# A change to a kernel

A Trainium2 kernel in Tile. Each change is traced through the code before it is run; then its result is given, and at the end why.

## The inputs

From the reference program:

~~~python
D_MODEL = 2048
BATCH = 1
SEQ = 256
DEPTH = 1
D_MIX = D_MODEL
HEAD_DIM = 64
NSA_HEADS = 16
NSA_KV_GROUPS = 2
NSA_REP = NSA_HEADS // NSA_KV_GROUPS
NSA_WIDTH = NSA_HEADS * HEAD_DIM
KV_WIDTH = NSA_KV_GROUPS * HEAD_DIM
CMP_BLOCK = 32
CMP_STRIDE = 16
CMP_HIDDEN = 256
SEL_BLOCK = 64
SEL_TOPK = 16
WINDOW = 512
Q_BLOCK = 128
FORCED_SCORE = 1.0e4
SSM_WIDTH = D_MIX - NSA_WIDTH
SSM_HEADDIM = 64
SSM_HEADS = SSM_WIDTH // SSM_HEADDIM
SSM_GROUPS = 4
SSM_REP = SSM_HEADS // SSM_GROUPS
SSM_STATE = 128
CONV_WIDTH = 4
CHUNK = 256
XBC_WIDTH = SSM_WIDTH + 2 * SSM_GROUPS * SSM_STATE
ROPE_THETA = 500000.0
ROT_DIM = HEAD_DIM // 4
N_EXPERT_GROUPS = 4
EXPERTS_PER_GROUP = 8
N_EXPERTS = N_EXPERT_GROUPS * EXPERTS_PER_GROUP
EXPERT_TOPK = 2
D_EXPERT = 512
MOE_BLOCK = 128
DEEPNORM_ALPHA = (2 * DEPTH) ** 0.25
DEEPNORM_BETA = (8 * DEPTH) ** -0.25
NORM_EPS = 1e-5
PROJ_WIDTHS = (NSA_WIDTH, 6 * KV_WIDTH, 3 * NSA_HEADS, SSM_WIDTH, XBC_WIDTH, SSM_HEADS)
~~~

The reference program's inputs, by name, type and shape:

~~~text
x: float32 [1, 256, 2048]
positions: int32 [1, 256]
w_in: float32 [1, 2048, 4928]
cmp_k_pe: float32 [1, 32, 64]
cmp_k_w1: float32 [1, 2048, 256]
cmp_k_b1: float32 [1, 256]
cmp_k_w2: float32 [1, 256, 64]
cmp_v_pe: float32 [1, 32, 64]
cmp_v_w1: float32 [1, 2048, 256]
cmp_v_b1: float32 [1, 256]
cmp_v_w2: float32 [1, 256, 64]
conv_w: float32 [1, 4, 1, 2048]
conv_b: float32 [1, 2048]
dt_bias: float32 [1, 16]
a_log: float32 [1, 16]
d_skip: float32 [1, 16]
ssm_norm_w: float32 [1, 1024]
w_out: float32 [1, 2048, 2048]
ln1_g: float32 [1, 2048]
ln1_b: float32 [1, 2048]
w_router_group: float32 [1, 2048, 4]
b_router_group: float32 [1, 4]
w_router_expert: float32 [1, 2048, 32]
b_router_expert: float32 [1, 32]
w_gate: float32 [1, 32, 2048, 512]
w_up: float32 [1, 32, 2048, 512]
w_down: float32 [1, 32, 512, 2048]
ln2_g: float32 [1, 2048]
ln2_b: float32 [1, 2048]
~~~

## The kernel

This version passes the check below. Parts that the changes do not touch are left out, as marked.

~~~python
import math
from contextlib import ExitStack
import numpy as np
import concourse.bass as bass
import concourse.tile as tile
from concourse import mybir
from concourse._compat import with_exitstack
F32 = mybir.dt.float32
F32R = mybir.dt.float32r
BF16 = mybir.dt.bfloat16
I32 = mybir.dt.int32
AF = mybir.ActivationFunctionType
OP = mybir.AluOpType
X = mybir.AxisListType.X
PSUM = bass.MemoryType.PSUM
P = 128
T = 256
D = 2048
KT = D // P
NEG = -1.0e30
ALPHA = 2.0 ** 0.25
EPS = 1e-5
TINY = float(np.finfo(np.float32).tiny)
INV_FREQ = (np.float32(500000.0) ** (-np.arange(0, 16, 2, dtype=np.float32) / np.float32(16))).astype(np.float32)
TWO_PI_1 = 6.28125
TWO_PI_2 = float(np.float32(2 * math.pi - 6.28125))
TWO_PI_3 = float(np.float32(2 * math.pi - 6.28125 - float(np.float32(2 * math.pi - 6.28125))))
MAGIC = 12582912.0
NE = 32
CAP = 64
FE = 512
NBLK = 7
RAW = (0, 1, 2, 3)
SPLIT = ((4, 5), (6, 7), (8, 9))
XT_HI, XT_LO = (10, 11), (12, 13)
QS = (14, 15)
KS = 16
YN_HI, YN_LO = 17, 18
XBC = (19, 20)
XTOK = (19, 20)
EARLY, CMP = 16, 19
CW1 = ((14, 15), (17, 18))
KHL, QHL = 20, (17, 20)
DXS, U2, ZS = 14, 15, 16
YS_HI, YS_LO = 10, 11
ACC = (12, 13)
HP = (10, 11)
RT = 19
XGS = 19
RING = (20, 14, 16, 15, 21, 22, 23, 17, 18, 0, 1, 2, 3, 8, 9, 4, 5, 6, 7) + ACC
WORK = 23
CHUNKS = ["a", "kv", "q0", "q1", "x0", "x1", "x2", "x3", "z0", "z1"]
COLUMNS = [("conv_w", 64), ("conv_b", 16), ("ssm_norm_w", 8), ("cmp_k_b1", 2), ("cmp_v_b1", 2),
           ("cmp_k_pe", 16), ("cmp_v_pe", 16), ("ln1_g", 16), ("ln1_b", 16)]
def bcast_rows(ap, n=P):
    return bass.AP(tensor=ap.tensor, offset=ap.offset, ap=[[0, n]] + [list(d) for d in ap.ap])
@with_exitstack
def block_kernel(ctx: ExitStack, tc: tile.TileContext, I: dict, out: bass.AP):
    nc = tc.nc
    pe, dve, act, pool = nc.tensor, nc.vector, nc.scalar, nc.gpsimd
    consts = ctx.enter_context(tc.tile_pool(name="consts", bufs=1))
    big = ctx.enter_context(tc.tile_pool(name="big", bufs=1))
    ps = ctx.enter_context(tc.tile_pool(name="ps", bufs=1, space=PSUM))
    ctx.enter_context(tc.manual_schedule())
    BANKS = {"acc": 3, "s": 2, "t": 2, "o": 1}
    def bank(tag, name, dt=F32):
        return ps.tile([P, 512], dt, name=name, tag=tag, bufs=BANKS[tag])
    extra = {}
    def slot(i, name, dt=F32):
        if i > 20:
            return extra[0].tile([P, 2048], dt, name=name, tag=f"s{i}")
        return big.tile([P, 2048], dt, name=name, tag=f"s{i}")
    def f(ap):
        return ap.bitcast(F32)
    x_raw = [slot(XTOK[h], f"xraw{h}") for h in range(2)]
    def load_x(c):
        nc.sync.dma_start(x_raw[c // 2][:, 1024 * (c % 2):1024 * (c % 2) + 1024], I["x_t"][c])
    early = slot(EARLY, "early")
    ident = consts.tile([P, P], F32, name="ident")
    dve.memset(ident, 1.0)
    pool.affine_select(ident, ident, pattern=[[1, P]], compare_op=OP.is_equal, fill=0.0, base=0,
                       channel_multiplier=-1)
    fctx = ExitStack()
    fr = fctx.enter_context(tc.tile_pool(name="front", bufs=1))
    wk = fctx.enter_context(tc.tile_pool(name="fwork", bufs=2))
    pos_i = fr.tile([P, 2], I32, name="pos_i")
    nc.scalar.dma_start(pos_i, I["positions"][0].rearrange("(a p) -> p a", p=P))
    posc_i = fr.tile([16, 1], I32, name="posc_i")
    dve.memset(posc_i, 0)
    pa = I["positions"]
    nc.scalar.dma_start(posc_i[0:15, :], bass.AP(tensor=pa.tensor, offset=pa.offset + 31, ap=[[16, 15], [1, 1]]))
    heads = fr.tile([P, 48], F32, name="heads")
    dtb, nega, dsk = [heads[:, 16 * j:16 * j + 16] for j in range(3)]
    columns = fr.tile([P, 284], F32, name="columns")
    pcol, cw2v = columns[:, :156], columns[:, 156:].rearrange("p (k c) -> p k c", k=2)
    off, at = {}, 0
    for n, r in COLUMNS:
        off[n] = at
        at += r
    def load_small():
        nc.scalar.dma_start(heads, bcast_rows(I["heads"]))
        nc.scalar.dma_start(columns, I["columns"])
    def load_small2():
        nc.sync.dma_start(ln1.rearrange("p j k -> p (j k)"), I["ln1_pk"])
    identb = fr.tile([P, P], BF16, name="identb")
    identr = fr.tile([P, P], F32R, name="identr")
    maskb = fr.tile([P, P], BF16, name="maskb")
    dve.memset(maskb, 0.0)
    pool.affine_select(maskb, maskb, pattern=[[-1, P]], compare_op=OP.is_ge, fill=NEG, base=0,
                       channel_multiplier=1)
    sel = early[:, 1568:1696].rearrange("p (j c) -> p j c", j=2)
    dve.memset(sel, 1.0)
    for j in range(2):
        pool.affine_select(sel[:, j], sel[:, j], pattern=[[-2, 64]], compare_op=OP.is_equal, fill=0.0, base=-j,
                           channel_multiplier=1)
    tri = fr.tile([P, T], F32, name="tri")
    dve.memset(tri, 1.0)
    pool.affine_select(tri, tri, pattern=[[1, T]], compare_op=OP.is_ge, fill=0.0, base=0,
                       channel_multiplier=-1)
    cm01 = fr.tile([P, 2, 16], F32, name="cm01")
    dve.memset(cm01, 1.0)
    pool.affine_select(cm01, cm01, pattern=[[P, 2], [-16, 16]], compare_op=OP.is_ge, fill=0.0, base=-31,
                       channel_multiplier=1)
    blockm = fr.tile([P, 8], F32, name="blockm")
    dve.memset(blockm, 1.0)
    pool.affine_select(blockm, blockm, pattern=[[-16, 8]], compare_op=OP.is_ge, fill=0.0, base=0,
                       channel_multiplier=1)
    pool.affine_select(blockm, blockm, pattern=[[16, 8]], compare_op=OP.is_ge, fill=0.0, base=15,
                       channel_multiplier=-1)
    oh2 = early[:64, 1408:1440].rearrange("p (j c) -> p j c", j=2)
    dve.memset(oh2, 1.0)
    for j in range(2):
        pool.affine_select(oh2[:, j], oh2[:, j], pattern=[[-1, 16]], compare_op=OP.is_equal, fill=0.0, base=-32 * j,
                           channel_multiplier=1)
    psel2 = early[:, 1280:1408].rearrange("p (j v c) -> p j v c", j=2, v=2)
    dve.memset(psel2, 1.0)
    for j in range(2):
        pool.affine_select(psel2[:, j], psel2[:, j], pattern=[[-64, 2], [-1, 32]], compare_op=OP.is_equal, fill=0.0,
                           base=-32 * j, channel_multiplier=1)
    psel = early[:, 1696:1760].rearrange("p (v c) -> p v c", v=2)
    dve.tensor_add(psel, psel2[:, 0], psel2[:, 1])
    ones = consts.tile([P, P], F32, name="ones")
    dve.memset(ones, 1.0)
    onesb = consts.tile([P, P], BF16, name="onesb")
    dve.memset(onesb, 1.0)
    strictb = consts.tile([P, P], BF16, name="strictb")
    dve.memset(strictb, 1.0)
    pool.affine_select(strictb, strictb, pattern=[[1, P]], compare_op=OP.is_gt, fill=0.0, base=0,
                       channel_multiplier=-1)
    epsc = consts.tile([P, 1], F32, name="epsc")
    dve.memset(epsc, EPS)
    slots = consts.tile([P, P], F32, name="slots")
    pool.iota(slots, pattern=[[1, P]], base=1, channel_multiplier=0, allow_small_or_imprecise_dtypes=True)
    desc = consts.tile([P, NE], F32, name="desc")
    pool.iota(desc, pattern=[[-1, NE]], base=NE, channel_multiplier=0, allow_small_or_imprecise_dtypes=True)
    bi = consts.tile([P, 8], F32, name="bi")
    pool.iota(bi, pattern=[[1, 8]], base=0, channel_multiplier=0, allow_small_or_imprecise_dtypes=True)
    ln1 = consts.tile([P, 2, KT], F32, name="ln1")
    dve.tensor_copy(identb, ident)
    dve.tensor_copy(identr, ident)
    cmneg = fr.tile([P, 2, 16], F32, name="cmneg")
    dve.tensor_scalar(cmneg, cm01, -1.0, -NEG, op0=OP.add, op1=OP.mult)
    ohr = fr.tile([64, 16], F32R, name="ohr")
    dve.tensor_add(ohr, oh2[:, 0], oh2[:, 1])
    pieces = [(n, 320 if n == "a" else 512, k4) for n in CHUNKS for k4 in range(4)]
    pieces += [(f"o{h}{c}", 512, 2 * h + k4) for h in range(2) for c in range(4) for k4 in range(2)]
    NP = len(pieces)
    raws, splits = {}, {}
    def load(i):
        if i >= NP:
            return
        n, w, k4 = pieces[i]
        t = slot(RAW[i % 4], f"raw{i}")[:, :4 * w]
        nc.sync.dma_start(t, I["w_a"][i] if n == "a" else I["w_dense"][i - 4])
        raws[i] = t.rearrange("p (k c) -> p k c", k=4)
    def split(i, half=None):
        if i >= NP:
            return
        n, w, k4 = pieces[i]
        if half != 1:
            hi = slot(SPLIT[i % 3][0], "w_hi", F32R).rearrange("p (k c) -> p k c", k=4)
            lo = slot(SPLIT[i % 3][1], "w_lo", F32R).rearrange("p (k c) -> p k c", k=4)
            splits[i] = hi, lo
        hi, lo = splits[i]
        for eng, ks in ((dve, slice(0, 2)), (pool if i > 3 else dve, slice(2, 4)))[0 if half is None else half:None if half is None else half + 1]:
# ... lines 186 to 195 left out
    def split_x(c):
        raw = x_raw[c // 2].rearrange("p (k t) -> p k t", t=T)
        for j in range(2):
            k = slice(4 * (c % 2) + 2 * j, 4 * (c % 2) + 2 * j + 2)
            hi = xh[c // 2][:, k]
            act.copy(hi, raw[:, k])
            dve.tensor_tensor(xl[c // 2][:, k], raw[:, k], f(hi), op=OP.subtract)
    cw1 = []
    def load_cw1(j):
        kv, h = j // 2, j % 2
        if h == 0:
            cw1.append([])
        t = slot(CW1[kv][h], "cw1")
        nc.sync.dma_start(t, I["cmp_w1"][j])
        cw1[kv].append(t.rearrange("p (k c) -> p k c", c=256))
    cs = fr.tile([P, 2, 2, 8], F32, name="cs")
    csc = fr.tile([16, 1, 2, 8], F32, name="csc")
    def rope_table(tab, pos, n, cols, name):
        pf = fr.tile([n, cols, 1], F32, name=name + "_pf")
        dve.tensor_copy(pf[:, :, 0], pos)
        ang = wk.tile([n, cols, 2, 8], F32, name=name + "_ang", tag="qrt")
        for j in range(8):
            dve.tensor_scalar(ang[:, :, :, j], pf.to_broadcast([n, cols, 2]), float(INV_FREQ[j]), None, op0=OP.mult)
        k = wk.tile([n, cols, 2, 8], F32, name=name + "_k", tag="qrs")
# ... lines 220 to 230 left out
    def rope(dst, src, cos, sin, tmp):
        x1, x2 = src[..., 0:8], src[..., 8:16]
        dve.tensor_mul(tmp[..., 0:8], x2, sin)
        dve.tensor_mul(tmp[..., 8:16], x1, sin)
        dve.tensor_mul(dst[..., 0:8], x1, cos)
        dve.tensor_mul(dst[..., 8:16], x2, cos)
        dve.tensor_sub(dst[..., 0:8], dst[..., 0:8], tmp[..., 0:8])
        dve.tensor_add(dst[..., 8:16], dst[..., 8:16], tmp[..., 8:16])
    pacc = {}
    yh, yl = {}, {}
    def xk(tl, kt):
        return tl[kt // 8][:, kt % 8]
    def mm(i):
# ... lines 244 to 251 left out
        if n[0] in "xz":
            for j in range(4):
# ... lines 254 to 257 left out
                for k in range(4):
                    kt = 4 * k4 + k
                    pe.matmul(dst, hi[:, k, s], xk(xh, kt), start=(first and k == 0 and j % 2 == 0), stop=False,
                              skip_group_check=True)
                    pe.matmul(dst, hi[:, k, s], xk(xl, kt), start=False, stop=False, skip_group_check=True)
                    pe.matmul(dst, lo[:, k, s], xk(xh, kt), start=False, stop=(last and k == 3),
                              skip_group_check=True)
        else:
# ... lines 266 to 268 left out
            for c, a in [(c, a) for c in cuts for a in range(2)]:
# ... lines 270 to 273 left out
                for k in range(4):
# ... lines 275 to 278 left out
                    else:
                        th, tl = xk(xh, kt)[:, s], xk(xl, kt)[:, s]
                    pe.matmul(dst, th, hi[:, k, c], start=(first and k == 0), stop=False, skip_group_check=True)
                    pe.matmul(dst, tl, hi[:, k, c], start=False, stop=False, skip_group_check=True)
                    pe.matmul(dst, th, lo[:, k, c], start=False, stop=(last and k == 3), skip_group_check=True)
                if i == NP - 1:
                    final_sums(c, a, pb[a][:, c])
        if last and i < NP - 1:
            evac(n, 1, pacc.pop(n)[1])
    def half_done(i, n, last):
        split(i + 2, 1)
        if last and i < NP - 1:
            evac(n, 0, pacc[n][0])
        for fn, args in mid.get(i, []):
            fn(*args)
    cmp_ = {}
    gates = fr.tile([P, 2, 16, 3], F32, name="gates")
    dt = fr.tile([P, 2, 16], F32, name="dt")
    v_sb = fr.tile([P, 2, 2, P], F32, name="v_sb")
# ... lines 298 to 300 left out
    acc = {}
    stats = consts.tile([P, 2, 8, 6], F32, name="stats")
    def conv(q4, b, p):
        cw0, cb0 = off["conv_w"], off["conv_b"]
        col = lambda r, ct: pcol[:, r + ct:r + ct + 1]
        cts = [4 * q4 + 2 * b + j for j in range(2)]
        src = [p[:, j * T:(j + 1) * T] for j in range(2)]
        dst = [xbc[q4 // 2][:, ct % 8] for ct in cts]
        for j in range(2):
            act.activation(dst[j], src[j], AF.Identity, scale=col(cw0 + 48, cts[j]), bias=col(cb0, cts[j]))
        for s in (1, 2, 3):
            for j in range(2):
                dve.scalar_tensor_tensor(dst[j][:, s:], src[j][:, :T - s], col(cw0 + 16 * (3 - s), cts[j]),
                                         dst[j][:, s:], op0=OP.mult, op1=OP.add)
    def evac_q(n, a, pq):
        p = pq.rearrange("p (h d) -> p h d", d=64)
        if a == 0:
            qhl[n] = slot(QHL[int(n[1])], "qhl", F32R).rearrange("p (a h u d) -> p a h u d", a=2, h=8, u=2)
        qr = wk.tile([P, 8, 64], F32, name="qr", tag="w2")
        act.activation(qr, p, AF.Copy, scale=0.125)
        tmp = wk.tile([P, 8, 16], F32, name="qrt")
        src = wk.tile([P, 8, 16], F32, name="qrs")
        dve.tensor_scalar(src, p[:, :, 0:16], 0.125, None, op0=OP.mult)
        rope(qr, src, cs[:, a, 0:1, :].to_broadcast([P, 8, 8]), cs[:, a, 1:2, :].to_broadcast([P, 8, 8]), tmp)
        qrs[n, a] = qr
    def split_q(n, a):
        qr, qh = qrs.pop((n, a)), qhl[n][:, a]
        act.copy(qh[:, :, 0], qr)
        dve.tensor_tensor(qh[:, :, 1], qr, f(qh[:, :, 0]), op=OP.subtract)
    def evac(n, a, pb):
# ... lines 331 to 337 left out
        elif n == "kv":
# ... lines 339 to 342 left out
            kr = wk.tile([P, 2, 2, 64], F32, name="kr", tag="w2")
            act.copy(kr, pk)
            dve.tensor_copy(v_sb[:, a], p[:, :, 1, :])
            tmp = wk.tile([P, 2, 2, 16], F32, name="krt", tag="qrt")
# ... lines 347 to 374 left out
    def final_sums(cut, a, p):
        h = cut.start // 256
        v = acc[a][:, 1536 + cut.start:1536 + cut.stop]
        dve.tensor_add(v, v, p)
        if h == 1 and a == 0:
            for b in range(2):
                sums_t(3, b, (0, 1))
        dve.bn_stats(stats[:, a, 6 + h], v)
    dta = fr.tile([P, 2, 16], F32, name="dta")
    nacs = fr.tile([P, 2, 16], F32, name="nacs")
    acr = fr.tile([64, T], F32R, name="acr")
    def gates_dt():
# ... lines 387 to 390 left out
        dneg = fr.tile([P, 2, 16], F32, name="dneg")
# ... lines 392 to 401 left out
    def decay_sums():
        p = bank("t", "p_acs")
        pa_ = p[:, :32].rearrange("p (a h) -> p a h", a=2)
        pe.matmul(pa_[:, 0], tri[:, :P], dta[:, 0], start=True, stop=True)
        pe.matmul(pa_[:, 1], ones, dta[:, 0], start=True, stop=False)
        pe.matmul(pa_[:, 1], tri[:, :P], dta[:, 1], start=False, stop=True)
        dve.tensor_copy(nacs, pa_)
        pat = bank("t", "p_act")[:16, :T]
        pe.matmul(pat, dta[:, 0], tri, start=True, stop=False)
        pe.matmul(pat[:, P:], dta[:, 1], tri[:, :P], start=False, stop=True)
        zero = wk.tile([64, T], F32, name="zero", tag="w1")
        dve.memset(zero, 0.0)
# ... lines 414 to 417 left out
    kcr = fr.tile([P, 2, 2, 16], F32R, name="kcr")
# ... lines 419 to 436 left out
    def cmp_hidden():
        ph = bank("t", "p_hid")[:, :256]
        for i in range(8):
            for kv in range(2):
                for j in range(2):
                    q = 32 * (2 * kv + j)
                    pe.matmul(ph[q:q + 32], kb[kv][:, 2 * i + j].rearrange("p g c -> p (g c)"),
                              cw1[kv][i // 4][:, (2 * i + j) % 8], start=(i == 0), stop=(i == 7),
                              skip_group_check=True)
        hs = wk.tile([P, 256], F32, name="hs", tag="w1")
        act.copy(hs, ph)
        cmp_[1] = hs
    def cmp_gelu():
# ... lines 450 to 454 left out
        for kv in range(2):
            b0 = off["cmp_k_b1" if kv == 0 else "cmp_v_b1"]
            ht = fr.tile([P, 2, 2, 16], F32, name=f"hidT{kv}")
# ... lines 458 to 462 left out
    def cmp_keys():
# ... lines 464 to 470 left out
        tmpc = fr.tile([16, 2, 16], F32, name="kct")
# ... lines 472 to 475 left out
    def cmp_keys_t():
        kc2 = cmp_[2]
        pkt = bank("t", "p_kct")[:, :32].rearrange("p (g c) -> p g c", g=2)
        for g in range(2):
            pe.transpose(pkt[:, g], kc2[:, g].rearrange("p u d -> p (u d)"), ident[:16, :16])
        dve.tensor_copy(kcr[:, :, 0], pkt)
        dve.tensor_tensor(kcr[:, :, 1], pkt, f(kcr[:, :, 0]), op=OP.subtract)
    vcb, pcT = {}, {}
    def cmp_values_rep(g):
        vcb["rep"] = wk.tile([P, 2, 8, 16], F32, name="rep", tag="w1")
        dve.tensor_copy(vcb["rep"], hidT[1][:, :, g, None, :].to_broadcast([P, 2, 8, 16]))
    def cmp_values(g):
        rep = vcb.pop("rep")
        vcb[g] = fr.tile([P, 8, 64], F32, name=f"vcb{g}")
        pvc = bank("t", "p_vc")[:, :64]
        for m in range(2):
            pe.matmul(pvc, rep[:, m].rearrange("p r c -> p (r c)"), cw2v[:, m], start=(m == 0), stop=(m == 1))
        dve.tensor_tensor(vcb[g], pvc[:, None, :].to_broadcast([P, 8, 64]),
                          blockm[:, :, None].to_broadcast([P, 8, 64]), op=OP.mult)
    ks_ = {}
    qs = {}
    def keys_t(a):
        if a == 0:
            ks_[0] = slot(KS, "kst", F32R).rearrange("p (h y g t) -> p h y g t", h=2, y=2, g=2)
        for h in range(2):
            pt = bank("t", "p_kt", F32R)
            for j in range(4):
                pe.transpose(pt[:, j * P:(j + 1) * P], khl[0][:, a, h, j].rearrange("p u d -> p (u d)"), identr)
            (act.copy if h else dve.tensor_copy)(
                ks_[0][:, h, :, :, a * P:(a + 1) * P], f(pt).rearrange("p (y g t) -> p y g t", y=2, g=2))
    def queries_t(half, a):
        if a == 0:
            qs[half] = slot(QS[half], f"qs{half}", F32R).rearrange("p (h t) -> p h t", t=T)
        for j in range(2):
            pt = bank("t", "p_qt", F32R)
            for h in range(4):
                pe.transpose(pt[:, h * P:(h + 1) * P], qhl[f"q{half}"][:, a, 4 * j + h].rearrange("p u d -> p (u d)"),
                             identr)
            (act.copy if j else dve.tensor_copy)(
                qs[half][:, 4 * j:4 * j + 4, a * P:(a + 1) * P], f(pt).rearrange("p (h t) -> p h t", h=4))
    def cmp_scores(g):
        for a in range(2):
            psc = bank("t", "p_sc")[:, :256].rearrange("p (h u c) -> p h u c", h=8, u=2)
            for h in range(8):
                pe.matmul(psc[:, h], qs[g][:, h, a * P:(a + 1) * P], kcr[:, g].rearrange("p u c -> p (u c)"),
                          start=True, stop=True)
            sc = wk.tile([P, 8, 16], F32, name="sc")
            dve.tensor_tensor(sc, psc[:, :, 0], cmneg[:, a, None, :].to_broadcast([P, 8, 16]), op=OP.add)
            dve.tensor_tensor(sc, sc, psc[:, :, 1], op=OP.add)
            scs[g, a] = sc
    def cmp_softmax(g, a):
        sc = scs[g, a]
        mx = wk.tile([P, 8], F32, name="scm")
# ... lines 529 to 532 left out
        sm = wk.tile([P, 8], F32, name="scs")
# ... lines 534 to 539 left out
    def cmp_probs_t(g):
        pt = bank("t", "p_pct")
        for a in range(2):
            pe.transpose(pt[:, a * P:(a + 1) * P], scs[g, a].rearrange("p h c -> p (h c)"), ident)
        pcT[g] = fr.tile([P, T], F32, name="pcT")
        act.copy(pcT[g], pt[:, :T])
    PR, PT = {}, {}
    def scores(h):
        g, hh = h // 8, h % 8
        pr = wk.tile([P, 2, 2, T], F32, name="pr")
        nm = wk.tile([P, 2, 2], F32, name="nm")
        sm = wk.tile([P, 2, 2], F32, name="sm")
        for a in (1, 0):
            nk = P * (a + 1)
            pS = bank("s", "p_s").rearrange("p (y t) -> p y t", y=2)
            for u in range(2):
                pe.matmul(pS[:, :, :nk], qs[g][:, hh, a * P:(a + 1) * P], ks_[0][:, u, :, g, :nk], start=(u == 0),
                          stop=False)
            pe.matmul(pS[:, :, nk - P:nk], identb, maskb[:, None, :].to_broadcast([P, 2, P]), start=False, stop=True)
            dve.reduce_max(nm[:, a], pS[:, :, :nk], axis=X, negate=True)
            for y in range(2):
# ... lines 561 to 569 left out
    def probs_t(h):
        pr = PR.pop(h)
        PT[h] = wk.tile([P, 2, 384], F32, name="pT")
        for y in range(2):
            pt = bank("t", "p_pt")[:, :384]
            pe.transpose(pt[:, 0:P], pr[:, 0, y, 0:P], ident)
            pe.transpose(pt[:, P:2 * P], pr[:, 1, y, 0:P], ident)
            pe.transpose(pt[:, 2 * P:3 * P], pr[:, 1, y, P:2 * P], ident)
            (act.copy if y else dve.tensor_copy)(PT[h][:, y], pt)
    def heads_out(hp):
# ... lines 580 to 584 left out
        for y in range(2):
            for u in range(2):
                pe.matmul(po[64 * u:64 * u + 64, :], v_sb[:, 0, y, 64 * g:64 * g + 64], PT[2 * hp + u][:, y, 0:256],
                          start=(y == 0), stop=False, skip_group_check=True)
            for u in range(2):
                pe.matmul(po[64 * u:64 * u + 64, P:], v_sb[:, 1, y, 64 * g:64 * g + 64],
                          PT[2 * hp + u][:, y, 256:384], start=False, stop=False, skip_group_check=True)
        pe.matmul(po, vcb[g][:, 2 * hq:2 * hq + 2].rearrange("p h d -> p (h d)"), pcT[g], start=False, stop=True,
                  skip_group_check=True)
        act.copy(yh["0"][:, hp], po)
        dve.tensor_tensor(yl["0"][:, hp], po, f(yh["0"][:, hp]), op=OP.subtract)
    ssm = {}
    def xbc_silu(h):
        v = xbc[h].rearrange("p c t -> p (c t)")
        act.activation(v, v, AF.Silu)
    def xs_t(j, a):
        if j == 0 and a == 0:
            ssm["dxs"] = slot(DXS, "dxs").rearrange("p (a h d) -> p a h d", a=2, d=64)
        pt = bank("t", "p_xs")
        for i in range(4):
            pe.transpose(pt[:, i * P:(i + 1) * P], xbc[0][:, 4 * j + i, a * P:(a + 1) * P], ident)
        dve.tensor_tensor(ssm["dxs"][:, a, 8 * j:8 * j + 8], pt.rearrange("p (h d) -> p h d", d=64),
                          dt[:, a, 8 * j:8 * j + 8, None].to_broadcast([P, 8, 64]), op=OP.mult)
    def decays(i):
        g = i // 2
        if i % 2 == 0:
# ... lines 611 to 613 left out
            cbm = wk.tile([P, 384], F32, name="cbm", tag="pT")
# ... lines 615 to 621 left out
        dc = wk.tile([P, 2, 384], F32, name="dc", tag="pr")
# ... lines 623 to 630 left out
    def heads_y(i):
# ... lines 632 to 634 left out
        py = bank("o", "p_y")[:, :T]
        for u in range(2):
            pe.matmul(py[64 * u:64 * u + 64, :], dxs[:, 0, 2 * i + u], dc[:, u, :T], start=True, stop=False,
                      skip_group_check=True)
        for u in range(2):
            pe.matmul(py[64 * u:64 * u + 64, P:], dxs[:, 1, 2 * i + u], dc[:, u, T:], start=False, stop=True,
                      skip_group_check=True)
        for u in range(2):
# ... lines 643 to 645 left out
    def z_silu(h):
        z = zs_[0][:, 4 * h:4 * h + 4].rearrange("p c t -> p (c t)")
        act.activation(z, z, AF.Silu)
    def gate_z(g):
        u = ssm["u2"][:, 2 * g:2 * g + 2]
        dve.tensor_mul(u, u, zs_[0][:, 2 * g:2 * g + 2])
    def norm_squares(g):
        u2 = ssm["u2"]
        if g == 0:
            yh["1"] = slot(YS_HI, "ys_hi", F32R).rearrange("p (c t) -> p c t", t=T)
            yl["1"] = slot(YS_LO, "ys_lo", F32R).rearrange("p (c t) -> p c t", t=T)
        ssm["sq", g] = wk.tile([P, 2, T], F32, name="sq", tag="w2")
        act.activation(ssm["sq", g], u2[:, 2 * g:2 * g + 2], AF.Square)
    def norm_var(g):
        sq = ssm.pop(("sq", g))
        pv = bank("t", "p_var")[:, :T]
        for n in range(2):
            pe.matmul(pv, ones, sq[:, n], start=(n == 0), stop=(n == 1))
        rs = wk.tile([P, T], F32, name="rs", tag="w1")
        act.activation(rs, pv, AF.Sqrt, scale=1.0 / 256.0, bias=epsc)
        ssm["rs", g] = rs
    def group_norm(g):
        u2 = ssm["u2"]
        rs = ssm.pop(("rs", g))
        dve.reciprocal(rs, rs)
        nw0 = off["ssm_norm_w"]
        for i in (2 * g, 2 * g + 1):
            dve.scalar_tensor_tensor(u2[:, i], u2[:, i], pcol[:, nw0 + i:nw0 + i + 1], rs, op0=OP.mult, op1=OP.mult)
    def norm_split(g):
        s = slice(2 * g, 2 * g + 2)
        act.copy(yh["1"][:, s], ssm["u2"][:, s])
        dve.tensor_tensor(yl["1"][:, s], ssm["u2"][:, s], f(yh["1"][:, s]), op=OP.subtract)
    def reload_x():
        for a in range(2):
            acc[a] = slot(ACC[a], f"acc{a}")
            nc.sync.dma_start(acc[a], I["x"][a * P:(a + 1) * P])
    rt = {}
    def load_router():
        t = slot(RT, "rt")
        rt["w"] = t[:, :576].rearrange("p (k c) -> p k c", c=36)
        rt["lts"] = t[:, 1744:2000]
        rt["at"] = [t[:, 576 + 512 * j:1088 + 512 * j].rearrange("p (k t) -> p k t", k=4) for j in range(2)]
        rt["bw"] = t[:, 1976:2048].rearrange("p (v c) -> p v c", v=2)
        rt["cw"] = t[:, 1672:1744].rearrange("p (v c) -> p v c", v=2)
        rt["b"] = t[:, 1600:1636]
        rt["sel"] = t[:, 1636:1672]
        nc.sync.dma_start(t[:, :576], I["w_router"])
        nc.sync.dma_start(rt["b"], bcast_rows(I["b_router"]))
    def router_weights():
        tmp = wk.tile([P, KT, 36], F32, name="rtt", tag="pr")
        dve.tensor_add(rt["sel"], ident[:, 0:36], ident[:, 64:100])
        pool.tensor_tensor(tmp, rt["w"], pcol[:, 140:156, None].to_broadcast([P, KT, 36]), op=OP.mult)
        dve.tensor_reduce(rt["bw"][:, 1], tmp.rearrange("p k c -> p c k"), axis=X, op=OP.add)
        pool.tensor_tensor(rt["w"], rt["w"], pcol[:, 124:140, None].to_broadcast([P, KT, 36]), op=OP.mult)
        dve.tensor_reduce(rt["bw"][:, 0], rt["w"].rearrange("p k c -> p c k"), axis=X, op=OP.add)
    def router_sums():
        pw = bank("t", "p_rw")[:, :72]
        pe.matmul(pw, ones, rt["bw"].rearrange("p v c -> p (v c)"), start=True, stop=True)
        dve.tensor_scalar(rt["cw"][:, 0], pw[:, :36], -1.0, None, op0=OP.mult)
        dve.tensor_tensor(rt["cw"][:, 1], pw[:, 36:], rt["b"], op=OP.add)
    def sums_t(c, a, ks=(0, 1, 2, 3)):
        pt = bank("t", "p_at")
        for k in ks:
            pe.transpose(pt[:, k * P:(k + 1) * P], acc[a][:, c * 512 + k * P:c * 512 + (k + 1) * P], ident)
        s = slice(ks[0], ks[-1] + 1)
        act.copy(rt["at"][a][:, s], pt.rearrange("p (k t) -> p k t", k=4)[:, s])
    def router(c, a, ks):
        for k in ks:
            pe.matmul(rt["lg"][:, a], rt["at"][a][:, k], rt["w"][:, 4 * c + k], start=False, stop=(k == 3),
                      skip_group_check=True)
    def router_t(c):
        if c == 0:
            rt["lt"] = bank("s", "p_lt")[:, :T]
        for k2, a, u in [(k2, a, u) for k2 in (0, 2) for a in range(2) for u in range(2)]:
            k = k2 + u
            pe.matmul(rt["lt"][64 * u:64 * u + 36, a * P:(a + 1) * P], rt["w"][:, 4 * c + k], rt["at"][a][:, k],
                      start=(c == 0 and k < 2 and a == 0), stop=(c == 2 and k > 1), skip_group_check=True)
    def router_back():
        lt = rt["lts"]
        dve.memset(lt, 0.0)
        for u in range(2):
            r = slice(64 * u, 64 * u + 36)
            (act.copy if u else dve.tensor_copy)(lt[r], rt["lt"][r])
    def router_sum():
        rt["lg"] = bank("s", "p_lg")[:, :72].rearrange("p (a c) -> p a c", a=2)
        for a in range(2):
            pe.matmul(rt["lg"][:, a], rt["lts"][:, a * P:(a + 1) * P], rt["sel"], start=(a == 0), stop=False,
                      skip_group_check=True)
    fill, mid = {}, {}
    def at_mid(i, fn, *args):
        mid.setdefault(i, []).append((fn, args))
    def at_piece(i, fn, *args):
        fill.setdefault(i, []).append((fn, args))
    at_mid(0, split_x, 2)
    at_mid(1, split_x, 3)
    at_piece(2, rope_table, cs, pos_i, P, 2, "cs")
    at_piece(3, rope_table, csc, posc_i, 16, 1, "csc")
    at_piece(4, cmp_blocks, 0)
    at_piece(5, cmp_blocks, 1)
    at_piece(5, gates_dt)
    for j in range(4):
        at_piece(3 + j, load_cw1, j)
    at_piece(7, load_small2)
    at_mid(8, decay_sums)
    at_mid(10, cmp_hidden)
    at_piece(10, cmp_gelu)
    at_piece(11, keys_t, 0)
    at_piece(11, cmp_values_rep, 0)
    at_mid(12, cmp_keys)
    at_mid(12, cmp_values, 0)
    at_mid(12, cmp_values_rep, 1)
    at_piece(12, keys_t, 1)
    at_piece(11, split_q, "q0", 0)
    at_mid(12, split_q, "q0", 1)
    at_piece(12, queries_t, 0, 0)
    at_mid(14, cmp_keys_t)
    at_mid(14, cmp_values, 1)
    at_piece(13, queries_t, 0, 1)
    at_mid(15, cmp_scores, 0)
    at_piece(15, split_q, "q1", 0)
    at_mid(16, split_q, "q1", 1)
    at_mid(16, cmp_softmax, 0, 0)
    at_mid(17, cmp_softmax, 0, 1)
    at_mid(18, cmp_probs_t, 0)
    at_mid(19, queries_t, 1, 0)
    at_mid(20, queries_t, 1, 1)
    at_mid(21, cmp_scores, 1)
    at_mid(22, cmp_softmax, 1, 0)
    at_mid(23, cmp_softmax, 1, 1)
    for h in range(16):
        at_piece(16 + h, probs_t, h)
        if h % 2:
            at_piece(17 + h, heads_out, h // 2)
    at_mid(25, cmp_probs_t, 1)
    for h in range(16):
        at_piece(14 + h, scores, h)
    at_mid(25, xbc_silu, 0)
    at_mid(32, xbc_silu, 1)
    for j in range(2):
        for a in range(2):
            at_mid((28, 29, 30, 32)[2 * j + a], xs_t, j, a)
    for i in range(8):
        at_piece(34 + i, decays, i)
        at_piece(36 + i, heads_y, i)
    at_piece(39, reload_x)
    at_mid(37, z_silu, 0)
    at_mid(41, z_silu, 1)
    for g in range(4):
        at_piece((39, 40, 42, 43)[g], gate_z, g)
        at_piece(41 + g, norm_squares, g)
        at_mid(43 + g, norm_var, g)
        at_piece(43 + g, group_norm, g)
        at_mid(45 + g if g < 3 else 47, norm_split, g)
    at_piece(44, load_router)
    at_piece(46, router_weights)
    at_mid(48, router_sums)
    for c in range(3):
        for a in range(2):
            at_mid(50 + 2 * c, sums_t, c, a)
        at_piece(50 + 2 * c, router_t, c)
    at_piece(54, router_back)
    at_mid(55, router_sum)
    wgate, wup, wdown, wdown_last = I["w_gate"], I["w_up"], I["w_down"], I["w_down_last"]
    LASTP = NE // 2 - 1
    DOWN = [(c, 512 * c, 512) for c in range(4)]
    DOWN_LAST = [(c // 2, 256 * c, 256) for c in range(8)]
    GU = [(k, 4) for k in range(0, KT, 4)], [(k, 2) for k in range(0, KT, 2)]
    items = []
    for pr in range(NE // 2):
        gu = [(nm, src, 2 * pr + u, q) for nm, src in (("g", wgate), ("u", wup)) for q in GU[pr == LASTP] for u in range(2)]
        dn = [("d", wdown, 2 * pr + u, (lo, w)) for c, lo, w in (DOWN_LAST if pr == LASTP else DOWN) for u in range(2)]
        items += gu[:14] + dn[:5] + gu[14:] + dn[5:] if pr == 0 else gu + dn
        if pr == LASTP - 2:
            items.append(("row", None, -1, None))
    ring = {"next": 0, "tiles": {}, "free": list(RING)}
    def second(i):
        return items[i][2] == 2 * LASTP + 1
    def ring_load(n=1):
        for i in range(ring["next"], min(ring["next"] + n, len(items))):
            nm, src, e, q = items[i]
            if second(i):
                at, t = ring["open"]
            else:
                at = ring["free"].pop(0)
                t = slot(at, "w" + nm)
                ring["open"] = at, t
            ring["next"] = i + 1
            ring["tiles"][nm, e, q] = t, at
            if nm == "row":
                nc.sync.dma_start(t[:8, :512], I["ln2_rows"])
                continue
            if e // 2 == LASTP:
                t = t[:, 1024 * (e % 2):1024 * (e % 2) + 1024]
            if nm == "d":
                lo, w = q
                nc.sync.dma_start(t, src[e, lo // 512] if w == 512 else wdown_last[e - 2 * LASTP, lo // w])
                t = t.rearrange("p (f d) -> p f d", f=4)
            else:
                nc.sync.dma_start(t, src[e, q[0] // 4][:, q[0] % 4 * FE:(q[0] % 4 + q[1]) * FE])
                t = t.rearrange("p (k f) -> p k f", f=FE)
            ring["tiles"][nm, e, q] = t, at
    def ring_take(*key):
        t, at = ring["tiles"].pop(key)
        shared = any(o == at for _, o in ring["tiles"].values())
        if at not in ACC and at != WORK and not shared:
            ring["free"].append(at)
        return t
    def ring_fill():
        while ring["next"] < len(items) and (ring["free"] or second(ring["next"])):
            ring_load()
    split_x(0)
    split(0)
    load_small()
    split_x(1)
    split(1)
    for i in range(NP):
        split(i + 2, 0)
        mm(i)
        for fn, args in fill.get(i, []):
            fn(*args)
        if i == 44:
            ring_load(3)
        if i == 48:
            fctx.close()
            extra[0] = ctx.enter_context(tc.tile_pool(name="extra", bufs=1))
            mo = ctx.enter_context(tc.tile_pool(name="moe", bufs=1))
            mw = ctx.enter_context(tc.tile_pool(name="mwork", bufs=1))
            gb1 = mo.tile([8, 512], F32, name="gb1", tag="gb1")
            nc.sync.dma_start(gb1, I["ln1_rows"])
            descf = mo.tile([P, NE], F32, name="descf")
            dve.tensor_scalar(descf, desc, 1.0 / 64.0, None, op0=OP.mult)
            ring_load(6)
    ring_load(len(RING) - 11)
    hpm = {a: slot(HP[a], f"hp{a}").rearrange("p (k q) -> p k q", q=P) for a in range(2)}
    def norm_stats(st, name):
        mv = mo.tile([P, 2, 2], F32, name="mv" + name)
        for a in range(2):
            dve.bn_aggr(mv[:, a], st[:, a])
        rstd = mo.tile([P, 2], F32, name="rstd" + name)
        act.activation(rstd, mv[:, :, 1], AF.Sqrt, bias=epsc)
        dve.reciprocal(rstd, rstd)
        nmr = mo.tile([P, 2], F32, name="nmr" + name)
        return mv[:, :, 0], rstd, nmr
    lg = mo.tile([P, 2, 36], F32, name="lg")
    sums_t(3, 0, (2, 3))
    router(3, 0, (0, 1))
    sums_t(3, 1, (2, 3))
    router(3, 1, (0, 1))
    mean, rstd, nmr = norm_stats(stats, "1")
    alid = mo.tile([8, 8], F32, name="alid")
    dve.tensor_scalar(alid, ident[:8, :8], ALPHA, None, op0=OP.mult)
    for a in range(2):
        router(3, a, (2, 3))
    hv = [hpm[a].rearrange("p k q -> p q k") for a in range(2)]
    av = [acc[a].rearrange("p (q k) -> p q k", k=KT) for a in range(2)]
    for a in range(2):
        dve.scalar_tensor_tensor(lg[:, a], rt["cw"][:, 0], mean[:, a:a + 1], rt["lg"][:, a], op0=OP.mult, op1=OP.add)
    for a in range(2):
        dve.scalar_tensor_tensor(lg[:, a], lg[:, a], rstd[:, a:a + 1], rt["cw"][:, 1], op0=OP.mult, op1=OP.add)
    dve.scalar_tensor_tensor(nmr, mean, -1.0, rstd, op0=OP.mult, op1=OP.mult)
    for c in range(4):
        for a in range(2):
            act.activation(hv[a][:, :, 4 * c:4 * c + 4], av[a][:, :, 4 * c:4 * c + 4], AF.Identity,
                           scale=rstd[:, a:a + 1], bias=nmr[:, a:a + 1])
    RES = {}
    def res_rows(j, tag="acc"):
        RES[j] = bank(tag, "p_row")
        pe.matmul(RES[j], alid[:, j:j + 1].to_broadcast([8, P]), gb1, start=True, stop=True)
    FIRST = (0, 1)
    for j in FIRST:
        res_rows(j)
    def residual(j, a):
        c = j % 4
        v = acc[a][:, 512 * c:512 * c + 512]
        if j < 4:
            t = v if c in FIRST else bank("acc", "p_rt")
            dve.tensor_tensor(t.rearrange("p (q k) -> p q k", k=KT), hv[a][:, 32 * c:32 * c + 32],
                              RES[j].rearrange("p (q k) -> p q k", k=KT), op=OP.mult)
            if c not in FIRST:
                dve.tensor_add(v, v, t)
        else:
            dve.tensor_tensor(v, v, RES[j], op=OP.add)
    def small_t(name, shape, dt_=F32):
        return mo.tile([P] + list(shape), dt_, name=name)
    mg = small_t("mg", [2])
    dve.reduce_max(mg, lg[:, :, 0:4], axis=X)
    key4 = small_t("key4", [2, 4])
    for a in range(2):
        dve.scalar_tensor_tensor(key4[:, a], lg[:, a, 0:4], mg[:, a:a + 1], desc[:, :4], op0=OP.is_equal, op1=OP.mult)
    kg = small_t("kg", [2])
    dve.reduce_max(kg, key4, axis=X)
    dve.tensor_tensor(key4, key4, kg[:, :, None].to_broadcast([P, 2, 4]), op=OP.not_equal)
    el = small_t("el", [2, NE])
    for a in range(2):
        dve.scalar_tensor_tensor(el[:, a].rearrange("p (g e) -> p g e", g=4), key4[:, a, :, None].to_broadcast([P, 4, 8]),
                                 NEG, lg[:, a, 4:36].rearrange("p (g e) -> p g e", g=4), op0=OP.mult, op1=OP.add)
    top = small_t("top", [2, 8])
    key = small_t("key", [2, NE])
    topk = small_t("topk", [2, 8])
    Mb = small_t("Mb", [2, NE], BF16)
    for a in range(2):
        dve.max(top[:, a], el[:, a])
    for a in range(2):
        dve.scalar_tensor_tensor(key[:, a], el[:, a], top[:, a, 1:2], descf, op0=OP.is_ge, op1=OP.mult)
    for a in range(2):
        dve.scalar_tensor_tensor(key[:, a], el[:, a], top[:, a, 1:2], key[:, a], op0=OP.is_gt, op1=OP.add)
    for a in range(2):
# ... lines 953 to 956 left out
    pe.matmul(prk[:, 0], strictb, Mb[:, 0], start=True, stop=True)
    pe.matmul(prk[:, 1], onesb, Mb[:, 0], start=True, stop=False)
    pe.matmul(prk[:, 1], strictb, Mb[:, 1], start=False, stop=True)
    pe.matmul(prk[:, 2], onesb, Mb[:, 0], start=True, stop=False)
    pe.matmul(prk[:, 2], onesb, Mb[:, 1], start=False, stop=True)
    R = small_t("R", [2, NE])
    dve.scalar_tensor_tensor(R, prk[:, 0:2], 1.0, Mb, op0=OP.add, op1=OP.mult)
    SEL, SW = {}, {}
    def one_hots(pr):
        S = mw.tile([P, 2, P], F32, name="S", bufs=2)
        dve.tensor_tensor(S.rearrange("p a (u s) -> p a u s", u=2), slots[:, None, None, :CAP].to_broadcast([P, 2, 2, CAP]),
                          R[:, :, 2 * pr:2 * pr + 2, None].to_broadcast([P, 2, 2, CAP]), op=OP.is_equal)
        SEL[pr] = S
    def gather(dst, S, c, tags=("t",)):
        pgs = [bank(t, "p_g") for t in tags]
        at = lambda k: pgs[k * len(tags) // 4][:, k * P:(k + 1) * P]
        for k in range(4):
            for a in range(2):
                pe.matmul(at(k), hpm[a][:, 4 * c + k], S[:, a], start=(a == 0), stop=(a == 1))
        for k in range(4):
            kk = 4 * c + k
            if c % 2:
                act.activation(dst[:, kk], at(k), AF.Identity, scale=ln1[:, 0, kk:kk + 1], bias=ln1[:, 1, kk:kk + 1])
            else:
                dve.tensor_scalar(dst[:, kk], at(k), ln1[:, 0, kk:kk + 1], ln1[:, 1, kk:kk + 1], op0=OP.mult, op1=OP.add)
    def weights_t(pr):
        S = SEL.pop(pr)
# ... lines 984 to 989 left out
        swT = mw.tile([P, T], F32R, name="swT")
        wsl = mw.tile([P, 1], F32, name="wsl")
# ... lines 992 to 995 left out
    def weighted(py, wsl, i):
        w = py.shape[-1]
        hi, lo = [WK[0][:, 512 * j:512 * j + w] for j in (i % 2, 2 + i % 2)]
        act.activation(hi, py, AF.Copy, scale=wsl)
        dve.scalar_tensor_tensor(lo, py, wsl, f(hi), op0=OP.mult, op1=OP.subtract)
        return hi, lo
    def combine(swT, ys, lo, w, fin=None, init=False):
        s = slice(lo, lo + w)
        for a in range(2):
# ... lines 1005 to 1014 left out
    def sums_first(lo, w):
        pcs = [bank("acc", "p_co")[:, :w] for _ in range(2)]
        for a in range(2):
            pe.matmul(pcs[a], ident, acc[a][:, lo:lo + w], start=True, stop=False)
        return pcs
    def combine_last(pcs, swT, ys, lo, w):
        for y, part in enumerate(ys):
            for a in range(2):
                pe.matmul(pcs[a], swT[:, a * P:(a + 1) * P], part, start=False, stop=(y == 1))
        for a in range(2):
            dve.bn_stats(st2[:, a, lo // 256], pcs[a])
            act.copy(acc[a][:, lo:lo + w], pcs[a])
    def hidden(pg, pu, xg):
        am, aT = xg[:, 8:12].rearrange("p k s -> p (k s)"), xg[:, 12:16]
        act.activation(am, pg, AF.Silu)
        dve.tensor_mul(am, am, pu)
        yield
        pt = bank("o", "p_ht")
        for q in range(4):
            pe.transpose(pt[:, q * P:(q + 1) * P], am[:, q::4], ident)
        act.copy(aT, pt.rearrange("p (q s) -> p q s", q=4))
        yield aT
    WK = {}
# ... lines 1038 to 1089 left out
    def split_rows2():
        raw = ring_take("row", -1, None)[:8, :512]
        gb["rows"] = mo.tile([64, 512], F32R, name="gb2", tag="gb1")
        gb["one"] = mo.tile([64, 8], F32R, name="one2")
        dve.memset(f(gb["rows"]), 0.0)
        dve.tensor_add(gb["one"], ident[:64, 0:8], ident[:64, 32:40])
        act.copy(gb["rows"][:8], raw)
        dve.tensor_tensor(gb["rows"][32:40], raw, f(gb["rows"][:8]), op=OP.subtract)
    def rows2(j):
        if j % 4 == 0:
            gb[j // 4] = slot(ring["free"].pop(0), f"row{j // 4}")
        p = bank("acc", "p_row")
        pe.matmul(p, gb["one"][:40, j:j + 1].to_broadcast([40, P]), gb["rows"][:40], start=True, stop=True)
        act.copy(gb[j // 4][:, 512 * (j % 4):512 * (j % 4) + 512], p)
    st2 = mo.tile([P, 2, 8, 6], F32, name="st2")
# ... lines 1105 to 1119 left out
    for pr in range(NE // 2):
# ... lines 1121 to 1142 left out
        if pr == 0:
            for a in range(2):
                acc[a] = slot(ACC[a], f"sum{a}")
            for j in FIRST:
                for a in range(2):
# ... lines 1148 to 1158 left out
                              stop=(q == 3), skip_group_check=True)
            ring_fill()
            ys = weighted(py, SW[pr][1], i)
            if late:
                combine(*late)
            if pr < LASTP and c in (0, 3):
                gather(xg, SEL[pr + 1], 2 + (c == 3))
            late = (SW[pr][0], ys, lo, w, pr == LASTP, pr == 0 and c not in FIRST)
        if pr < LASTP:
            combine(*late)
        else:
            combine_last(sums_first(*late[2:4]), *late[:4])
        SW.pop(pr)
    OVER = ring["free"][:4]
    nblk = nc.values_load(tabi[0:1, 8:9], min_val=0, max_val=NBLK)
    ov = mw
    with tc.For_i(0, nblk, 1) as b:
        e = nc.values_load(tabi[0:1, bass.ds(b, 1)], engines=[mybir.EngineType.SP], min_val=0, max_val=NE - 1)
        indb = ov.tile([P, NE], F32, name="indb")
        dve.tensor_copy(indb, ind[:, bass.ds(b, 1), :].rearrange("p o e -> p (o e)"))
        baseb = ov.tile([P, 1], F32, name="baseb")
        dve.tensor_copy(baseb, base[:, bass.ds(b, 1)])
        S = ov.tile([P, 2, P], F32, name="oS", tag="S", bufs=2)
        rs = ov.tile([P, 2, 2], F32, name="ors")
        for a in range(2):
            t1 = ov.tile([P, NE], F32, name="ot1")
            dve.tensor_mul(t1, R[:, a], indb)
            dve.reduce_sum(rs[:, a, 0:1], t1, axis=X)
            dve.tensor_sub(rs[:, a, 0:1], rs[:, a, 0:1], baseb)
            dve.tensor_mul(t1, wt[:, a], indb)
            dve.reduce_sum(rs[:, a, 1:2], t1, axis=X)
            dve.tensor_scalar(S[:, a], slots, rs[:, a, 0:1], None, op0=OP.is_equal)
        xg = slot(XGS, "oxg").rearrange("p (k s) -> p k s", s=P)
        for c in range(4):
            gather(xg, S, c)
        pt = bank("o", "p_sw")
        for a in range(2):
            pe.transpose(pt[:, a * P:(a + 1) * P], S[:, a], ident)
        for a in range(2):
            pe.matmul(pt[:, T:T + 1], S[:, a], rs[:, a, 1:2], start=(a == 0), stop=(a == 1), skip_group_check=True)
        swT = ov.tile([P, T], F32R, name="oswT", tag="swT")
        wsl = ov.tile([P, 1], F32, name="owsl", tag="wsl")
        act.copy(swT, pt[:, :T])
        act.copy(wsl, pt[:, T:T + 1])
        pg, pu = bank("s", "p_gate"), bank("s", "p_up")
        n = 0
        for src, pp in ((wgate, pg), (wup, pu)):
            for q in range(4):
                t = slot(OVER[n % 4], "w_o")
                n += 1
                nc.sync.dma_start(t, src[bass.ds(e, 1), q].rearrange("o p x -> p (o x)"))
                t = t.rearrange("p (k f) -> p k f", f=FE)
                for k in range(4):
                    kk = 4 * q + k
                    pe.matmul(pp, xg[:, kk], t[:, k], start=(kk == 0), stop=(kk == KT - 1))
        hid = hidden(pg, pu, slot(XGS, "oam").rearrange("p (k s) -> p k s", s=P))
        next(hid)
        aT = next(hid)
        for c in range(4):
            t = slot(OVER[n % 4], "w_o")
            n += 1
            nc.sync.dma_start(t, wdown[bass.ds(e, 1), c].rearrange("o p x -> p (o x)"))
            t = t.rearrange("p (f d) -> p f d", f=4)
            py = bank("acc", "p_dn")
            for q in range(4):
                pe.matmul(py, aT[:, q], t[:, q], start=(q == 0), stop=(q == 3))
            ys = weighted(py, wsl, c)
            combine(swT, ys, 512 * c, 512, True)
    mean, rstd, nmr = norm_stats(st2, "2")
    dve.scalar_tensor_tensor(nmr, mean, -1.0, rstd, op0=OP.mult, op1=OP.mult)
    units = [(a, slice(c * 512, (c + 1) * 512)) for a in range(2) for c in range(4)]
    def normed(i):
        a, s = units[i]
        act.activation(acc[a][:, s], acc[a][:, s], AF.Identity, scale=rstd[:, a:a + 1], bias=nmr[:, a:a + 1])
    def scaled(i):
        a, s = units[i]
        v = acc[a][:, s]
        if i % 2 == 0:
            dve.scalar_tensor_tensor(v, v, mean[:, a:a + 1], gb[0][:, s], op0=OP.subtract, op1=OP.mult)
        else:
            dve.tensor_mul(v, v, gb[0][:, s])
    def shifted(i):
        a, s = units[i]
        v = acc[a][:, s]
        if i % 2 == 0:
            dve.scalar_tensor_tensor(v, v, rstd[:, a:a + 1], gb[1][:, s], op0=OP.mult, op1=OP.add)
        else:
            pool.tensor_tensor(v, v, gb[1][:, s], op=OP.add)
    def store(i):
        a, s = units[i]
        nc.sync.dma_start(out[0][a * P:(a + 1) * P, s], acc[a][:, s])
    for i in (1, 3, 5, 7):
        normed(i)
    for fn, i in ((scaled, 0), (shifted, 0), (scaled, 1), (shifted, 1), (scaled, 3), (shifted, 3), (scaled, 2), (scaled, 5),
                  (shifted, 5), (shifted, 2), (scaled, 7), (shifted, 7), (scaled, 4), (shifted, 4), (scaled, 6),
                  (shifted, 6)):
        fn(i)
    for i in (0, 1, 3, 2, 5, 4, 7, 6):
        store(i)
_INS = ['x', 'positions', 'w_in', 'cmp_k_pe', 'cmp_k_w1', 'cmp_k_b1', 'cmp_k_w2', 'cmp_v_pe', 'cmp_v_w1',
        'cmp_v_b1', 'cmp_v_w2', 'conv_w', 'conv_b', 'dt_bias', 'a_log', 'd_skip', 'ssm_norm_w', 'w_out', 'ln1_g',
        'ln1_b', 'w_router_group', 'b_router_group', 'w_router_expert', 'b_router_expert', 'w_gate', 'w_up',
        'w_down', 'ln2_g', 'ln2_b']
def _laid_out(inputs):
    v = {name: np.asarray(inputs[name]) for name in _INS}
    flat = lambda name: v[name].reshape(-1)
    rows = lambda m: m.reshape(-1, 4, P, m.shape[1]).transpose(0, 2, 1, 3).reshape(-1, P, 4 * m.shape[1])
    w_in, w_out, x = v["w_in"][0], v["w_out"][0], v["x"][0]
    a = {"x": x, "positions": v["positions"], "x_t": rows(np.ascontiguousarray(x.T))}
    a["w_a"] = rows(np.concatenate([w_in[:, 1024:1280], w_in[:, 1792:1840], w_in[:, 4912:4928]], axis=1))
    at = {"kv": 1280, "q0": 0, "q1": 512, "z0": 1840, "z1": 2352}
    at.update({f"x{j}": 2864 + 512 * j for j in range(4)})
    dense = [rows(w_in[:, at[n]:at[n] + 512]) for n in CHUNKS[1:]]
    dense += [rows(w_out[1024 * h:1024 * h + 1024, 512 * c:512 * c + 512]) for h in range(2) for c in range(4)]
    a["w_dense"] = np.concatenate(dense)
    k_tiles = lambda m: m.reshape(-1, P, m.shape[1]).transpose(1, 0, 2).reshape(P, -1)
    a["cmp_w1"] = np.stack([k_tiles(v[n][0][1024 * h:1024 * h + 1024]) for n in ("cmp_k_w1", "cmp_v_w1") for h in range(2)])
    a["cmp_w2"] = k_tiles(v["cmp_k_w2"][0])
    cols = np.concatenate([flat(n) for n, _ in COLUMNS]).reshape(-1, P).T
    a["columns"] = np.concatenate([cols, k_tiles(v["cmp_v_w2"][0])], axis=1)
    a["heads"] = np.concatenate([flat("dt_bias"), flat("a_log"), flat("d_skip")])
    a["w_router"] = k_tiles(np.concatenate([v["w_router_group"][0], v["w_router_expert"][0]], axis=1))
    a["b_router"] = np.concatenate([flat("b_router_group"), flat("b_router_expert")])
    a["ln1_pk"] = np.concatenate([flat("ln1_g").reshape(P, KT), flat("ln1_b").reshape(P, KT)], axis=1)
    a["ln1_rows"] = np.concatenate([flat("ln1_g"), flat("ln1_b")]).reshape(8, 512)
    a["ln2_rows"] = np.concatenate([flat("ln2_g"), flat("ln2_b")]).reshape(8, 512)
    for name in ("w_gate", "w_up"):
        a[name] = v[name][0].reshape(NE, P, 4, 4 * FE).transpose(0, 2, 1, 3)
    down = v["w_down"][0].reshape(NE, P, 4, D)
    cut = lambda m, n: m.reshape(len(m), P, 4, n, D // n).transpose(0, 3, 1, 2, 4).reshape(len(m), n, P, -1)
    a["w_down"], a["w_down_last"] = cut(down, 4), cut(down[-2:], 8)
    return {name: np.ascontiguousarray(m) for name, m in a.items()}
def kernel(**inputs):
    import concourse.bacc as bacc
    from concourse.bass_utils import run_bass_kernel_spmd
    nc = bacc.Bacc("TRN2", target_bir_lowering=False, num_devices=1)
    arrays, aps = {}, {}
    for name, a in _laid_out(inputs).items():
        arrays["in_" + name] = a
        aps[name] = nc.dram_tensor("in_" + name, a.shape, mybir.dt.from_np(a.dtype), kind="ExternalInput").ap()
    out = nc.dram_tensor("out", (1, T, D), F32, kind="ExternalOutput").ap()
    with tile.TileContext(nc) as tc:
        block_kernel(tc, aps, out)
    r = run_bass_kernel_spmd(nc, [arrays], core_ids=[0])
    return r.results[0]["out"]
~~~

## The check

Each version is built for the chip and then run in the instruction-level simulator with its race detector on. The run must end, and the outputs must be finite and agree with the reference within bounds. A version can fail by a data race, a semaphore race, a deadlock, NaN or inf, wrong values, a read of memory that it has not written, or a refusal by the build. The simulator fills memory that was never written with NaN and refuses most reads of bytes that still belong to an earlier tile. Tile gives a tile its slot at its first write; tiles of one tag take their slots in the order in which the code first writes them, while other ready work may be reordered; a deadlock over slots is found when the kernel is built.

## Change 1, to the kernel above

~~~diff
--- before.py
+++ after.py
@@ -47,7 +47,7 @@
 HP = (10, 11)
 RT = 19
 XGS = 19
-RING = (20, 14, 16, 15, 21, 22, 23, 17, 18, 0, 1, 2, 3, 8, 9, 4, 5, 6, 7) + ACC
+RING = (20, 14, 16, 15, 21, 22, 23, 24, 25, 17, 18, 0, 1, 2, 3, 8, 9, 4, 5, 6, 7) + ACC
 WORK = 23
 CHUNKS = ["a", "kv", "q0", "q1", "x0", "x1", "x2", "x3", "z0", "z1"]
 COLUMNS = [("conv_w", 64), ("conv_b", 16), ("ssm_norm_w", 8), ("cmp_k_b1", 2), ("cmp_v_b1", 2),
@@ -1291,7 +1291,7 @@
 def kernel(**inputs):
     import concourse.bacc as bacc
     from concourse.bass_utils import run_bass_kernel_spmd
-    nc = bacc.Bacc("TRN2", target_bir_lowering=False, num_devices=1)
+    nc = bacc.Bacc("TRN2", target_bir_lowering=False, num_devices=1, dynamic_dma_scratch_size=1024)
     arrays, aps = {}, {}
     for name, a in _laid_out(inputs).items():
         arrays["in_" + name] = a
~~~

### Trace

1. Hunks.
 - `RING` gains 24 and 25 between 23 and 17. This touches SBUF tags s24 and s25 in pool `extra`, the pairing of every later item with a slot, and the count in `ring_load(len(RING) - 11)`.
 - `Bacc(...)` gains `dynamic_dma_scratch_size=1024`. This touches the SBUF reserve for software descriptors.
 - No PSUM tag or semaphore is named.

2. Does the smaller scratch starve any DMA? The Trainium skill's SBUF page says that the reserve is 16 KiB per partition and belongs to the descriptor rings of DMAs issued from GpSimd. Every printed `dma_start` is on `nc.sync` or `nc.scalar`; `pool` does only `affine_select`, `iota` and `tensor_tensor`. No printed DMA uses the rings.

3. Does it fit? Taking the argument as bytes per partition, 229376 - 1024 = 228352.
 - Slots 0..20 and 21..25 are 26 × 8192 = 212992, leaving 15360.
 - `consts`: ident 512, ones 512, onesb 256, strictb 256, epsc 32, slots 512, desc 128, bi 32, ln1 128, stats 384 = 2752.
 - `mo`, printed: gb1 2048, one2 32, descf 128, lg 288, alid 32, two sets of mv/rstd/nmr 192, mg/key4/kg 96, el 256, top 64, key 256, topk 64, Mb 128, R 256, st2 384 = 4224.
 - `mw`, printed: S 2 × 1024, swT 1024, wsl 32, indb 128, baseb 32, ors 32, ot1 128 = 3424.
 - The sum is 10400, leaving at most 4960 for unseen tiles such as `wt`, `ind`, `base` and `tabi`. `ind` with 8 × 32 floats is 1024 and `wt` with 2 × 32 floats is 256. No overflow shows, though the unseen tiles leave the total open.

4. Are s24 and s25 usable at first load? `slot` sends `i > 20` to `extra[0]`, which is created at i == 48 before `ring_load(6)`.
 - `ring_load(3)` at 44 pops 20, 14, 16, as before.
 - `ring_load(6)` pops 15, 21, 22, 23, 24, 25, all legal; 17 and 18 move to the next call.
 - The third call now loads 23 - 11 = 12: 17, 18, 0, 1, 2, 3, 8, 9, 4, 5, 6, 7.
 - Loaded in all: 3 + 6 + 12 = 21, formerly 3 + 6 + 10 = 19. The free list holds 12, 13, the `ACC` slots, in both versions. Loading 17 and 18 later is harmless.

5. Which items now meet slots 12 and 13? For pr 0 the list is `gu[:14] + dn[:5] + gu[14:] + dn[5:]`. `gu` has 2 × 4 × 2 = 16 entries and `dn` 8.
 - Items 0..13 are gu, 14..18 are dn[0..4], 19 and 20 are gu[14] and gu[15], 21..23 are dn[5..7].
 - Before: items 19 and 20 went to 12 and 13. These are up weights q = 3 of experts 0 and 1.
 - Now: items 19 and 20 go to 6 and 7, and `free.pop(0)` gives 12 and 13 to items 21 and 22. `ring_take` appends freed slots behind them, so no printed path lets other slots come first. Item 21 is dn[5] = (c 2, expert 1); item 22 is dn[6] = (c 3, expert 0).

6. When does the running sum take those slots? Under `if pr == 0:` stands `acc[a] = slot(ACC[a], f"sum{a}")`, then `for j in FIRST: for a in range(2):`, whose body is left out. It sits ahead of the down steps with `stop=(q == 3)`, `ring_fill()` and `weighted`. In the old pairing the tenants of 12 and 13 were up weights, whose last reads are the up products, needed by `hidden` before any down product. So each slot was free for `sum0` and `sum1`.

7. What now? For c 0 the down step reads dn[0], dn[1], and `combine(*late)` must add into `acc` columns 0..511 one step later. The tenants of 12 and 13 are last read at c 2 and c 3.
 - Case one: the loads of items 21 and 22 come before the first write of `sum0`/`sum1`. That first write waits for release by the c 2 and c 3 down matmuls. Those stand later on in-order PE, behind the c 0 `combine` matmuls, which need `hi` and `lo`. `lo` is a DVE write queued behind the `FIRST` residual on blocked DVE. The cycle closes.
 - Case two: the loads come after the sum's first write, from the printed `ring_fill()`. `sum0` and `sum1` live to the final `store`, so the weight DMA waits for kernel end and the c 2 matmul waits for that DMA. This also closes.

8. Do PSUM banks offer escape? `RES[0]` and `RES[1]` hold two of three "acc" banks until the `FIRST` residual reads them, so banks tighten the cycle. `combine`'s body and the residual call are left out; either order in step 7 stalls.

9. Weighing. The space total in step 3 is tight yet shows room; the scratch closes. The shifted pairing puts two down weights under the accumulators whose first use precedes those weights' last read. That is certain on every schedule, and the slot cycle is expected to be found at build as a deadlock.

Verdict before the run: it deadlocks (chance of passing: 6 in 100).

### Result

The version deadlocked.

~~~text
DeadlockException: Deadlock detected!
Tile sum0_4501 (needed by I-4503, InstTensorTensor from kernel.py::922) is waiting for a slot of tag 's12' of pool 'big' (bufs=1); all of that tag's slots are held by wd_4311.
Tile p_dn_4551 (needed by I-4552, InstMatmult from kernel.py::1158) is waiting for a slot of tag 'acc' of pool 'ps' (bufs=3); all of that tag's slots are held by p_dn_4523, p_row_4250, p_row_4252.
Tile wd_4560 (needed by I-4561, InstDMACopy from kernel.py::841) is waiting for a slot of tag 's9' of pool 'big' (bufs=1); all of that tag's slots are held by wd_4199.
If the tiles on a line above must be live at the same time, raise bufs= for their tag or give some of them another tag.
  line 1300, in kernel: with tile.TileContext(nc) as tc:
~~~

## Trying a fix

Step 7's first case holds: `wd_4311`, on `s12`, blocks `sum0_4501`. Stalled DVE keeps `p_row_4250`, `p_row_4252` and `p_dn_4523`, so `p_dn_4551` waits; `wd_4560` waits on `wd_4199`. The `RING` line did this: items 19 and 20 must get 12 and 13, still after the third load.

~~~diff
--- before.py
+++ after.py
@@ -48,5 +48,5 @@
 RT = 19
 XGS = 19
-RING = (20, 14, 16, 15, 21, 22, 23, 24, 25, 17, 18, 0, 1, 2, 3, 8, 9, 4, 5, 6, 7) + ACC
+RING = (20, 14, 16, 15, 21, 22, 23, 24, 25, 17, 18, 0, 1, 2, 3, 8, 9, 4, 5) + ACC + (6, 7)
 WORK = 23
 CHUNKS = ["a", "kv", "q0", "q1", "x0", "x1", "x2", "x3", "z0", "z1"]
@@ -876,5 +876,5 @@
             dve.tensor_scalar(descf, desc, 1.0 / 64.0, None, op0=OP.mult)
             ring_load(6)
-    ring_load(len(RING) - 11)
+    ring_load(len(RING) - 13)
     hpm = {a: slot(HP[a], f"hp{a}").rearrange("p (k q) -> p k q", q=P) for a in range(2)}
     def norm_stats(st, name):
~~~

The third load again takes ten items, 9 to 18, ending on slot 5. Items 19 and 20, the last up weights, get 12 and 13; items 21 and 22 get 6 and 7. The up weights are read before the down products, so the sums can start. The left-out loads likely keep their former timing. The chief risk is space: at most 4960 bytes remain for unseen tiles. Chance of passing: 84 in 100.

The patched version passed the check.

The run confirms that this placement removes the slot cycle and that the space suffices; the patched version was not run on a chip. It cures the fault and keeps slots 24 and 25 and the smaller scratch, two edits that no run tested alone. The third load takes ten items instead of twelve, so 6 and 7 wait behind 12 and 13. "items 19 and 20 must get 12 and 13": other items read early enough would do.

## Why change 1 failed

Rule, from the code and the message: with one buffer per tag, a tenant's last read must not depend on the next tenant's first write, nor, where the engine's order is fixed as here by `manual_schedule`, on work queued behind that write. A wait for an earlier read that can finish on its own is harmless.

Before the change, fourteen `gu` items and the five of `dn[:5]` filled exactly the 19 slots ahead of `ACC`. The two up weights `gu[14]` and `gu[15]` therefore fell on 12 and 13, and were read before any down product.

On a chip. The build stops while the instructions are being ordered, so no program exists and nothing reaches a chip.

The trace in hindsight. The forecast was right. Step 5 decided it, with the pairing of `dn[5]` and `dn[6]` to slots 12 and 13; steps 6 and 7 carried it to the cycle.

The message picks case one of step 7. It also shows that TensorE stops sooner than the c 0 `combine`, likely at the c 1 product, for want of the bank that step 8 raised.

Steps 7 and 8 rested on the left-out residual call and refill for the order; the message confirms the stall. The doubts over space and scratch in steps 2 and 3 are settled for the check by the patched version, which keeps slots 24 and 25 and the smaller scratch and passes.

To carry over. When a slot ring changes length, recount which item falls on each specially reserved slot, and check that this item's last read can be reached without the first write of the slot's next tenant or, where the order is fixed as by `manual_schedule`, anything queued behind that write.
